# A change to a kernel

A Trainium2 kernel in raw Bass. Each change is traced through the code before it is run; then its result is given, and at the end why.

## The inputs

From the reference program:

~~~python
D_MODEL = 1024
BATCH = 1
SEQ = 1024
DEPTH = 1
ATTN_HEADS = 8
KV_HEADS = 2
Q_PER_KV = ATTN_HEADS // KV_HEADS
HEAD_DIM = 64
D_ATTN = ATTN_HEADS * HEAD_DIM
D_KV = KV_HEADS * HEAD_DIM
WINDOW = 128
BLOCK = 128
NUM_BUCKETS = 32
MAX_DISTANCE = 128
D_SSM = 512
SSM_GROUP = 16
N_SSM_GROUPS = D_SSM // SSM_GROUP
SSM_STATE = 64
N_DIRS = 2
N_BRANCHES = 2
EPS = 1e-6
NEG_INF = -1e30
D_IN = D_ATTN + 2 * D_KV + D_ATTN + 2 * D_SSM + N_BRANCHES * D_MODEL
SPLITS = (D_ATTN,
          D_ATTN + D_KV,
          D_ATTN + 2 * D_KV,
          2 * D_ATTN + 2 * D_KV,
          2 * D_ATTN + 2 * D_KV + D_SSM,
          2 * D_ATTN + 2 * D_KV + 2 * D_SSM)
GRID_W = 64
CTX_LEN = 256
D_RWKV = 512
D_CONV = 512
RWKV_HEAD = 64
RWKV_HEADS = D_RWKV // RWKV_HEAD
CONV_WIDTH = 3
LORA_W = 64
LORA_A = 64
LORA_G = 128
N_EXPERTS = 16
EC_CAPACITY = 2
D_EXPERT = 1024
NORM_EPS = 1e-6
GN_EPS = 64e-5
RWKV_COLS = 3 * D_RWKV + LORA_W + LORA_A + LORA_G
CONV_COLS = 3 * D_CONV
def setup_inputs(seed=0):
    out = dict(first_inputs(seed))
    for name, value in second_inputs(seed + 1).items():
        if name != "x":
            out[name + "_2"] = value
    return out
def setup_inputs(seed=0):
    import zlib
    import numpy as np
    out = dict(_drawn_inputs(seed))
    spreads = {}
    factors = {'norm_gain': 8.0,
     'b_gate': 8.0,
     'attn_sink': 8.0,
     'rel_bias_table': 2.845,
     'ssm_a_re': 64.0,
     'ssm_a_im': 40.56,
     'ssm_log_dt': 40.432,
     'ssm_b_re': 54.728,
     'ssm_b_im': 53.576,
     'ssm_c_re': 53.4,
     'ssm_c_im': 53.264,
     'b_glu': 8.0,
     'ctx_2': 16.882,
     'c_ctx_2': 23.427,
     'norm1_g_2': 5.202,
     'norm2_g_2': 35.408,
     'w_lora_up_2': 64.0,
     'a0_2': 2.703,
     'k_k_2': 43.808,
     'k_a_2': 4.899,
     'gn_g_2': 180.909,
     'gn_b_2': 200.0,
     'final_g_2': 7.427,
     'w0_2': 3.311}
    for name, (base, spread) in spreads.items():
        noise = np.random.default_rng([zlib.crc32(name.encode()), seed]).standard_normal(out[name].shape)
        drawn = base * np.exp(spread * noise) if base else spread * noise
        out[name] = __import__('jax').numpy.asarray(drawn.astype(out[name].dtype))
    for name, factor in factors.items():
        out[name] = (out[name] * factor).astype(out[name].dtype)
    return out
~~~

## The kernel

This version passes the check below. Parts that the changes do not touch are left out, as marked.

~~~python
import concourse.bass as bass
from concourse import mybir
from concourse.alu_op_type import AluOpType as ALU
from contextlib import ExitStack
from itertools import product
f32 = mybir.dt.float32
u32 = mybir.dt.uint32
f32r = mybir.dt.float32r
ACT = mybir.ActivationFunctionType
AX = mybir.AxisListType
ds = bass.ds
P = 128
S = 1024
D = 1024
KD = D // P
NB = S // P
# ... lines 17 to 21 left out
CT = 8
NCH = S // CT
PG = 8
PASSES = GN // PG
GP = PG // 2
class Own:
    def __init__(self, eng, sem, i=0, per=0):
        self.eng, self.sem, self.i, self.per, self.n = eng, sem, i, per, 0
# ... lines 30 to 41 left out
def spread(ap, axis, n):
    ap = ap.unsqueeze(axis)
    shape = list(ap.shape)
    shape[axis] = n
    return ap.to_broadcast(shape)
class Phase:
    def __init__(self, nc, name):
        self.nc, self.name, self.ctx, self.sems, self.at = nc, name, ExitStack(), [], {}
# ... lines 50 to 57 left out
        self.at[name] = (self.nc.sbuf_base + 31) // 32 * 32
        return self.ctx.enter_context(self.nc.sbuf_tensor(f"{self.name}_{name}", shape, dt))
    def over(self, name, shape, dt, offset):
        return self.nc.alloc_sbuf_tensor_at(f"{self.name}_{name}", shape, dt, offset=offset)
    def ps(self, name, shape):
        return self.ctx.enter_context(self.nc.psum_tensor(f"{self.name}_{name}", shape, f32))
    def sem(self, name):
        self.sems.append(self.nc.alloc_semaphore(f"{self.name}_{name}"))
        return self.sems[-1]
# ... lines 67 to 76 left out
def project_main(nc, T, I, parts, pj, rot, kept, w, w_loaded):
    DG, BLOCKS = 2 * GP, PJ_N - PJ_FREE
# ... lines 79 to 105 left out
        summed, evacuated = [q["summed0"], q["summed1"]], [q["evacuated0"], q["evacuated1"]]
# ... lines 107 to 356 left out
def attention(nc, T, I, pj, hT, uc, trow_dram, sinks):
    W, KEYS, ITS = I["onehot"].shape[1], 3 * P, 2 * NB
# ... lines 359 to 365 left out
        row = ph.sb("row", [8, W])
# ... lines 367 to 389 left out
        flat = lambda m: m.rearrange("p b x -> p (b x)")
# ... lines 391 to 552 left out
def s5(nc, T, uc, I, yT, pj, rot, kept, branch, ahead):
    DG = 2 * GP
    W = 2 * DG * NCH
    with Phase(nc, "s5") as ph:
# ... lines 557 to 561 left out
        part = ph.sb("part", [P, DG, NCH])
# ... lines 563 to 590 left out
        with nc.Block() as block:
# ... lines 592 to 625 left out
            def _(pool):
# ... lines 627 to 629 left out
                def decays(a):
                    if a >= 2:
                        pool.wait_ge(q["scanned"], 4 * a - 4)
                    for i, d in enumerate(sides):
                        dg = slice(a * DG + i * GP, a * DG + (i + 1) * GP)
                        to = dec[:, a % 2, d, 1:] if i == 0 else dec[:, a % 2, d, 0:NCH - 1]
# ... lines 636 to 646 left out
            def _(act):
# ... lines 648 to 660 left out
                def outputs(a):
# ... lines 662 to 664 left out
                    to = yg[:].rearrange("p t (g b) c -> p b g t c", b=2)
                    for b in range(2):
                        nc.scalar.activation(to[:, b], pB[:, b, :].rearrange("p (g t c) -> p g t c", t=CT, c=GC), ACT.Gelu_apprx_tanh).then_inc(q["gelu_done"], 1)
                def turned(a):
                    act.wait_ge(q["y_back"], a + 1)
                    to = yT[:, a, :].rearrange("p (n t) -> p t n", t=CT)
# ... lines 671 to 693 left out
            def _(pe):
# ... lines 695 to 739 left out
                def back(a):
# ... lines 741 to 767 left out
            def _(dve):
# ... lines 769 to 772 left out
                flat = lambda m: m.rearrange("p d n -> p (d n)")
                for a in range(PASSES):
# ... lines 775 to 787 left out
                    for r in range(2):
                        to, src, f = (flat(m[:, 0:GP]) for m in (ma[:, r], ws[:, r], dec[:, a % 2]))
                        V.tensor_tensor_scan(to, f, src, 0.0, ALU.mult, ALU.add).then_inc(q["scanned"], 1)
                        to, src, f = (flat(m[:, GP:DG])[:, ::-1] for m in (ma[:, r], ws[:, r], dec[:, a % 2]))
# ... lines 792 to 800 left out
                    V.tensor_tensor(x[:, 0, :, 1:NCH + 1], ws[:, 0], mb[:, 1], ALU.subtract).then_inc(q["x_ready"], 1)
                    V.tensor_tensor(x[:, 1, :, 1:NCH + 1], ws[:, 1], mb[:, 0], ALU.add).then_inc(q["x_ready"], 1)
# ... lines 803 to 953 left out
def out_norm(nc, name, parts, w_dram, split, x_dram, gain, y_dram, n_dram):
    wh, wl = split
    with Phase(nc, name) as ph:
        w = ph.sb("w", [P, 4, D])
        row = ph.sb("row", [P, D])
        sh = ph.sb("sh", [P, 2, KD, P], f32r)
        sl = ph.sb("sl", [P, 2, KD, P], f32r)
        xt = ph.sb("xt", [P, 2, D])
# ... lines 962 to 1082 left out
def first_norm(nc, T, I, hT, gain, parts, ring, mod_dram, rest, first_w, first_w_loaded):
    with Phase(nc, "n1") as ph:
        xt = ph.sb("xt", [P, 4, D])
# ... lines 1086 to 1099 left out
        rows = lambda m: slice(32 * m, 32 * m + 2)
# ... lines 1101 to 1248 left out
CTX = 256
TOK = CTX + S
# ... lines 1251 to 1253 left out
HP = 4
CK = 64
NCK = TOK // CK
CTX_CK = CTX // CK
GN_EPS = 64e-5
DECAY = 0.6065306597126334
def mixer_norms(nc, T, blocks, parts, mod_rows, n1_row, ab, constants):
    N, RAW = len(blocks), CTX // P
    with Phase(nc, "n2") as ph:
        xt = ph.sb("xt", [P, 4, D])
# ... lines 1264 to 1266 left out
        rows = ph.sb("rows", [2, 2 * D])
# ... lines 1268 to 1390 left out
def mixer_projections(nc, w_conv, w_rwkv, hT, taps, bx_dram, mu, cls, pT, c_cols, ada_w, ada_b, mod_dram):
    ORDER, NC = (1, 0, 2), 4
    CONV, TILES = 3 * NC, 3 * NC + RW_N
    cuts = [(0, CTX), (CTX, CTX + 512), (CTX + 512, TOK)]
    with Phase(nc, "sp") as ph:
# ... lines 1396 to 1404 left out
        one = ph.sb("one", [P, 1])
        spare = pT[:].rearrange("p j t -> p (j t)")
        AW, N_A = 8, 4 * KD
        aw = spare[:, 0:AW * 1024].rearrange("p (s m f) -> p s m f", m=2, f=512)
        part = spare[:, AW * 1024:AW * 1024 + 4096].rearrange("p (m f) -> p m f", f=512)
        mod = spare[:, AW * 1024 + 4096:AW * 1024 + 5120].rearrange("p (g f) -> p g f", f=512)
        row = lambda m: slice(32 * m, 32 * m + 1)
# ... lines 1412 to 1418 left out
        with nc.Block() as block:
            @block.sync
            def _(sp):
                def load(i):
                    if i:
                        sp.wait_ge(q["w_split"], i)
                    src = w_conv[i // 3, :, ORDER[i % 3]] if i < CONV else w_rwkv[i - CONV]
# ... lines 1426 to 1431 left out
                for i in range(TILES):
# ... lines 1433 to 1440 left out
                    if i == CONV + 3:
                        sp.wait_ge(q["added"], 2 * MC)
                        for m in range(MC):
                            to = mod_dram[0:1, 2 * D:6 * D].rearrange("o (g m f) -> o g m f", g=2, f=512)
# ... lines 1445 to 1461 left out
                def product(i, banks, cols):
                    for bank, (a, e) in zip(banks, cols):
                        for k in range(KD):
                            last = split_product(nc, acc[:, bank, 0:e - a], (wh[:, i % 2], wl[:, i % 2]), hT, k, slice(a, e), k == 0, k == KD - 1)
                    last.then_inc(q["summed"], 1)
# ... lines 1467 to 1493 left out
            def _(act):
                flat = lambda m: m.rearrange("p c n -> p (c n)")
# ... lines 1496 to 1585 left out
def rwkv_prepare(nc, T, I, pT, nkk, asum, ac_dram, bonus_dram):
# ... lines 1587 to 1590 left out
    with Phase(nc, "rp") as ph:
# ... lines 1592 to 1603 left out
        sums = ph.ps("sums", [P, 2, 512])
# ... lines 1605 to 1613 left out
        with nc.Block() as block:
# ... lines 1615 to 1722 left out
            def _(dve):
# ... lines 1724 to 1730 left out
                def scan(u):
# ... lines 1732 to 1736 left out
                    to, src = ac[:, s % 2, 1, b, 0:w], lw[:, u % 2, 0:w]
                    if d:
                        to, src = to[:, ::-1], src[:, ::-1]
# ... lines 1740 to 1755 left out
                def products(n):
                    c, b = piece(n)
                    x = own_x[c]
                    w, at = x.stop - x.start, slice(CTX + x.start, CTX + x.stop)
# ... lines 1760 to 1805 left out
def rwkv_chunks(nc, T, I, pT, nkk, ac_dram, y, ahead, weigh):
    LEVELS = 5
    with Phase(nc, "rc") as ph:
# ... lines 1809 to 1820 stand in the diff
            q.append(s)
            b = {}
            b["ar"] = ph.sb(f"ar{d}", [P, 2, HP, 2 * CK])
            b["bk"] = ph.sb(f"bk{d}", [P, 2, HP, 2, CK])
            b["near"] = ph.sb(f"near{d}", [P, 2, 2, 2, HP, CK])
            b["rows"] = ph.sb(f"rows{d}", [P, 2, HP, 2 * CK])
            b["uv"] = ph.sb(f"uv{d}", [P, 2, HP, CK])
            b["x"] = ph.sb(f"x{d}", [P, 2, HP, CK])
            for n in ("xt", "xi", "last_t"):
                b[n] = ph.sb(f"{n}{d}", [P, HP, CK])
            for n in ("e_neg", "tmp", "t1", "vst", "g", "sum", "S"):
                b[n] = ph.sb(f"{n}{d}", [P, HP, CK])
            e = ph.sb(f"e{d}", [P, HP, CK + 1])
            b["e_in"], b["e_out"] = (e[:, :, 1:], e[:, :, :CK]) if d == 0 else (e[:, :, :CK], e[:, :, 1:])
            b["one"], b["last"] = (e[:, :, 0:1], e[:, :, CK:]) if d == 0 else (e[:, :, CK:], e[:, :, 0:1])
# ... lines 1836 to 1843 stand in the diff
            return X[d][:].rearrange("p f (o s t) -> p f o s t", o=2, t=CK)
        def key_slots(d, c):
            m = t[d]["bk"][:, c % 2].rearrange("p (j a) b t -> p j (a b) t", a=2)
# ... lines 1847 to 1851 left out
        def part(bank, d):
            return bank[:, d * HP * CK:(d + 1) * HP * CK].rearrange("p (h t) -> p h t", t=CK)
        def paired(m):
            return m.rearrange("p (j f) t -> p j f t", f=2)
        def over(m):
            return spread(spread(m, 1, HP // 2), 2, 2)
        def at(c, d):
            if d == 0:
                return c * CK
            return (CTX if c < CTX_CK else TOK + CTX) - CK - c * CK
        def at_ac(c, d):
            return slice(at(c, d), at(c, d) + CK)
        def y_at(c, d):
            return (c * CK - CTX) if d == 0 else (TOK - CK - c * CK)
        def runs(c, first=0, end=NCK):
            return first <= c < end
        with nc.Block() as block:
# ... lines 1869 to 1885 left out
            def _(pool):
                G = nc.gpsimd
                def rows(m, c, d):
# ... lines 1889 to 1915 left out
                def k_raw(c, d, first=1):
                    if runs(c, first):
                        b, s = t[d], q[d]
                        pool.wait_ge(s["k_bias"], c + 1)
                        if c >= 2:
                            pool.wait_ge(joint["rows_done"], 2 * (c - 1))
                        G.tensor_tensor(key_slots(d, c)[1], halves(b["tmp"][:]), halves(rows(KB, c, d)), ALU.mult).then_inc(s["k_raw"], 1)
# ... lines 1923 to 1929 left out
                def a_scaled(c, d, first=1):
                    if runs(c, first):
                        b, s = t[d], q[d]
                        pool.wait_ge(s["decays"], 2 * c + 2)
                        if c >= 2:
                            pool.wait_ge(joint["g_done"], c - 1)
                        G.tensor_tensor(b["ar"][:, c % 2, :, 0:CK], nkk[:, :, at(c, d):at(c, d) + CK], b["e_out"], ALU.mult).then_inc(s["a_scaled"], 1)
                def r_scaled(c, d, first=1):
                    if runs(c, first):
                        b, s = t[d], q[d]
                        pool.wait_ge(s["decays"], 2 * c + 2)
# ... lines 1941 to 1947 stand in the diff
                        b, s = t[d], q[d]
                        if c:
                            pool.wait_ge(joint["v_done"], c)
                        G.tensor_copy(halves(b["vst"][:])[:, :, ::-1], halves(rows(VB, c, d))).then_inc(s["v_staged"], 1)
                def state(c, d):
                    if runs(c, end=NCK - 1):
# ... lines 1954 to 1956 left out
                        pool.wait_ge(s["state"], c + 1)
                        G.tensor_tensor(b["S"][:], b["sum"][:], b["e_end"][:, c % 2].to_broadcast([P, HP, CK]), ALU.mult).then_inc(s["state"], 1)
# ... lines 1959 to 1969 left out
                for k in range(NCK + 4):
# ... lines 1971 to 1991 left out
            def _(act):
                A = nc.scalar
                def decay_out(c, d):
                    if runs(c):
# ... lines 1996 to 2000 left out
                        A.activation(b["e_neg"][:], b["ac"][:, c % 2, 1], ACT.Exp, scale=DECAY).then_inc(s["decays"], 1)
                def decay_in(c, d):
                    if runs(c):
# ... lines 2004 to 2008 left out
                        A.activation(b["e_in"], b["ac"][:, c % 2, 1], ACT.Exp, scale=-DECAY).then_inc(s["decays"], 1)
                def kept(c, d):
                    if runs(c):
                        b, s = t[d], q[d]
                        act.wait_ge(s["decays"], 2 * c + 2)
                        if c >= 2:
                            act.wait_ge(s["state"], c)
                        A.activation(b["e_end"][:, c % 2], b["last"], ACT.Copy).then_inc(s["kept"], 1)
# ... lines 2017 to 2029 stand in the diff
                        if c:
                            act.wait_ge(joint["u_done"], c)
# ... lines 2032 to 2039 stand in the diff
                        act.wait_ge(joint["u_done"], c + 1)
                        own = halves2(t[d]["uv"][side])[:, :, :, e, :]
                        A.activation(own, W[side, :, 2 * d * CK:2 * (d + 1) * CK].rearrange("p f (j t) -> p f j t", t=CK), ACT.Copy).then_inc(q[d]["u_ready"], 1)
                def key_rows(c, d, j):
                    if runs(c, end=NCK - 1):
                        act.wait_ge(joint["rows_done"], 2 * c + j + 1)
                        own = t[d]["rows"][:, c % 2, 2 * j:2 * j + 2].rearrange("p h t -> p (h t)")
                        A.activation(own, Z[:, d * HP * CK:(d + 1) * HP * CK], ACT.Copy).then_inc(q[d]["rows_ready"], 1)
                def v_rows(c, d, e):
                    if runs(c):
                        side = slice(e * CK, (e + 1) * CK)
                        act.wait_ge(joint["v_done"], c + 1)
                        if c:
                            act.wait_ge(joint["s_done"], c)
                        if c > CTX_CK:
                            act.wait_ge(joint["y_crossed"], c - CTX_CK)
                        own = halves2(t[d]["uv"][side])[:, :, :, 1 - e, :]
                        A.activation(own, part(Z, d)[side].rearrange("p (j f) t -> p f j t", f=2), ACT.Copy).then_inc(q[d]["v_rows"], 1)
                act.wait_ge(cleared, 6)
                for k in range(NCK + 2):
# ... lines 2060 to 2063 left out
                    filled(k - 1, 1)
                    v_rows(k - 2, 1, 0)
                    v_rows(k - 2, 1, 1)
                    v_rows(k - 2, 0, 0)
# ... lines 2068 to 2079 stand in the diff
                    decay_in(k, 1)
                    factored(k - 1, 1, 1)
                    factored(k - 1, 0, 1)
                    key_rows(k - 1, 0, 0)
# ... lines 2084 to 2092 left out
            def _(dve):
                V = nc.vector
                def first_factors():
                    b, s = t[1], q[1]
                    tk = slice(at(0, 1), at(0, 1) + CK)
# ... lines 2098 to 2106 left out
                    V.tensor_tensor(b["tmp"][:], b["tmp"][:], spread(ka[:, 1], 2, CK), ALU.add).then_inc(s["k_bias"], 1)
# ... lines 2108 to 2112 left out
                    V.tensor_tensor(b["ar"][:, 0, :, 0:CK], nk, b["e_out"], ALU.mult).then_inc(s["a_scaled"], 1)
                    V.tensor_tensor(b["ar"][:, 0, :, CK:], pT[:, RB:RB + HP, tk], b["e_in"], ALU.mult).then_inc(s["r_scaled"], 1)
                    dve.wait_ge(s["k_raw"], 1)
                    V.tensor_tensor(own_k, own_k, e_neg, ALU.mult).then_inc(s["k_scaled"], 1)
                def first(c, d):
                    if runs(c):
                        b, s = t[d], q[d]
                        dve.wait_ge(joint["firsts_done"], c + 1)
                        dve.wait_ge(s["filled"], c + 1)
                        V.copy_predicated(paired(b["x"][:, c % 2]), over(T.level[d][0][:].bitcast(u32)), crossed(d)).then_inc(s["x_ready"], 1)
                def masked(c, d):
                    if runs(c):
                        b, s = t[d], q[d]
                        dve.wait_ge(s["low_done"], c + 1)
                        for f in range(2):
                            to = b["near"][:, c % 2, f].rearrange("p o (j a) t -> p o j (a t)", a=2)
                            V.tensor_tensor(to, near(d)[:, f].rearrange("p o (j a) t -> p o j (a t)", a=2), spread(T.masks[d][:], 2, 2), ALU.mult).then_inc(s["near_ready"], 1)
                def advanced(c, d, l):
# ... lines 2131 to 2137 stand in the diff
                        if l == 0:
                            dve.wait_ge(s["x_ready"], c + 1)
                            if c:
# ... lines 2141 to 2174 stand in the diff
                    if runs(c, end=NCK - 1):
                        b, s = t[d], q[d]
                        dve.wait_ge(joint["s_done"], c + 1)
                        V.tensor_tensor(paired(b["sum"][:]), crossed(d), paired(b["S"][:]), ALU.add).then_inc(s["summed"], 1)
                for d in range(2):
                    V.memset(t[d]["one"], 1.0).then_inc(cleared, 1)
                for d in range(2):
                    V.memset(t[d]["S"][:], 0.0).then_inc(cleared, 1)
                    V.tensor_copy(t[d]["last_t"][:], spread(T.ident2[:], 1, HP)).then_inc(cleared, 1)
# ... lines 2184 to 2186 left out
                for d in range(2):
                    dve.sem_inc(q[d]["state"], 1)
                    dve.sem_inc(q[d]["y_added"], 1)
                for k in range(NCK + 3):
# ... lines 2191 to 2195 left out
                    last_factor(k - 2, 0)
                    summed(k - 3, 1)
                    summed(k - 3, 0)
                    first(k - 1, 1)
# ... lines 2200 to 2215 stand in the diff
                    turned(k - 1, 0, 2)
                    advanced(k - 1, 1, 2)
                    turned(k - 1, 1, 3)
                    advanced(k - 1, 0, 2)
# ... lines 2220 to 2224 left out
            @block.tensor
            def _(pe):
                M = nc.tensor.matmul
# ... lines 2228 to 2237 stand in the diff
                        f = c ^ s ^ d
                        k, at = slice(f * CK, (f + 1) * CK), (2 * d + j) * CK
                        last = M(W[c * CK:(c + 1) * CK, f, at:at + CK], l(t[d], j, f, c)[k], r(t[d], j, f, c)[k], start=True, stop=True)
                    return last
                def stacked(l):
# ... lines 2243 to 2253 stand in the diff
                        pair = slice(2 * j, 2 * j + 2)
                        last = nc.tensor.transpose(out[:, pair].rearrange("p h t -> p (h t)"), m[:, pair].rearrange("p h t -> p (h t)"), T.ident[:])
                    return last
                def each(name, count):
                    for d in range(2):
                        pe.wait_ge(q[d][name], count)
                def firsts(c):
                    if runs(c):
                        each("b_scaled", c + 1)
                        each("a_scaled", c + 1)
                        if c >= 2:
                            each("summed", c - 1)
                        crossing(lambda b, j, f, a: b["ar"][:, c % 2, 2 * j + a, 0:CK], lambda b, j, f, a: b["bk"][:, c % 2, 2 * j + a, a]).then_inc(joint["firsts_done"], 1)
                def lower(c, d):
                    if runs(c):
# ... lines 2269 to 2273 left out
                        if c:
                            pe.wait_ge(s["t1_ready"], LEVELS * c)
                            pe.wait_ge(s["near_ready"], 2 * c)
                        for h, f in product(range(HP), range(2)):
                            k = slice(f * CK, (f + 1) * CK)
                            last = M(near(d)[:, f, :, h], b["bk"][k, sl, h].rearrange("p a t -> p (a t)"), b["ar"][k, sl, h].rearrange("p (o t) -> p o t", o=2), start=True, stop=True)
                        last.then_inc(s["low_done"], 1)
                def chained_x(c, d, l):
                    if runs(c):
                        b, s = t[d], q[d]
                        if l == 0:
                            pe.wait_ge(s["near_ready"], 2 * c + 2)
# ... lines 2286 to 2333 stand in the diff
                            each("rows_ready", 2 * c + 1)
                        else:
                            each("k_scaled", c + 1)
                            if c:
                                each("v_rows", 2 * c)
                        for d, h in product(range(2), range(2)):
                            at = (2 * d + h) * 2 * CK
                            last = nc.tensor.transpose(Z[:, at:at + 2 * CK], t[d]["bk"][:, c % 2, 2 * j + h].rearrange("p a t -> p (a t)"), T.ident[:])
                        last.then_inc(joint["rows_done"], 1)
                def v_rows(c):
                    if runs(c):
                        each("v_staged", c + 1)
                        if c < NCK - 1:
                            each("rows_ready", 2 * c + 2)
                        else:
                            each("v_rows", 2 * c)
                        for d in range(2):
                            last = turned(part(Z, d), t[d]["vst"])
                        last.then_inc(joint["v_done"], 1)
                def state(c):
                    if runs(c, end=NCK - 1):
# ... lines 2355 to 2375 stand in the diff
                    advanced(k - 1, 1, 1)
                    advanced(k - 1, 0, 1)
                    solved(k - 2)
# ... lines 2379 to 2386 left out
                    state(k - 2)
# ... lines 2388 to 2391 left out
def rwkv_output(nc, T, I, pT, y, bonus_dram, bonus, bx_dram, xmid, mod_dram, split, ow, ow_loaded, xm, row):
    wh, wl = split
    halves = [slice(0, 512), slice(512, 1024)]
    with Phase(nc, "ro") as ph:
# ... lines 2396 to 2417 left out
        with nc.Block() as block:
# ... lines 2419 to 2475 left out
                def product(u):
                    b, h = u // 2, u % 2
                    pe.wait_ge(q["s_lo"], b + 1)
                    if u >= 3:
                        pe.wait_ge(q["evacuated"], u - 2)
                    for k in range(4):
                        if u == 0:
                            pe.wait_ge(q["w_lo"], k + 1)
                        nc.tensor.matmul(prod[:, u % 3, :], sh[:, b % 2, k, :], wh[:, 4 + k, halves[h]], start=(k == 0), stop=False)
                        nc.tensor.matmul(prod[:, u % 3, :], sh[:, b % 2, k, :], wl[:, 4 + k, halves[h]], start=False, stop=False)
                        last = nc.tensor.matmul(prod[:, u % 3, :], sl[:, b % 2, k, :], wh[:, 4 + k, halves[h]], start=False, stop=(k == 3))
                    last.then_inc(q["product"], 1)
# ... lines 2488 to 2539 left out
            def _(act):
                A = nc.scalar.activation
# ... lines 2542 to 2605 left out
            def _(dve):
                V = nc.vector
                def rows(h):
# ... lines 2609 to 2715 left out
def out_scored(nc, T, I, aT, split, xm, mod_dram, y_dram, h_dram, scores):
    wh, wl = split
    KA = 4
    with Phase(nc, "o2") as ph:
# ... lines 2720 to 2723 left out
        part = ph.sb("part", [P, 2, P])
# ... lines 2725 to 2796 left out
                def product(b, k):
                    if k == 0:
                        pe.wait_ge(q["s_lo"], b + 1)
                        if b >= 2:
                            pe.wait_ge(q["added"], b - 1)
                    for h in range(2):
                        n = slice(h * 512, (h + 1) * 512)
                        nc.tensor.matmul(acc[:, b % 2, h, :], sh[:, b % 2, k, :], wh[:, k, n], start=(k == 0), stop=False)
                        nc.tensor.matmul(acc[:, b % 2, h, :], sh[:, b % 2, k, :], wl[:, k, n], start=False, stop=False)
                        last = nc.tensor.matmul(acc[:, b % 2, h, :], sl[:, b % 2, k, :], wh[:, k, n], start=False, stop=(k == KA - 1))
                    if k == KA - 1:
                        last.then_inc(q["summed"], 1)
# ... lines 2809 to 3020 left out
        T.ones_bd, T.mean_bd = (b2.sb(n, [P, P]) for n in ("ones_bd", "mean_bd"))
        T.ident2 = b2.sb("ident2", [P, CK])
        T.masks = [b2.sb(f"masks{d}", [P, 2, 2 * CK]) for d in range(2)]
        T.level = [[b2.sb(f"level{d}{l}", [P, CK]) for l in range(6)] for d in range(2)]
# ... lines 3025 to 3061 left out
NE = 16
# ... lines 3063 to 3068 left out
def route(nc, T, I, scores, chosen, weight, ahead):
    with Phase(nc, "rt") as ph:
# ... lines 3071 to 3081 left out
        both = ph.sb("both", [SIDES, CAP])
# ... lines 3083 to 3094 left out
        with nc.Block() as block:
# ... lines 3096 to 3146 left out
            def _(dve):
                V = nc.vector
                me = Own(dve, q["own"])
                most, total, inverse = (per_token[:, i] for i in range(3))
# ... lines 3151 to 3212 left out
def experts(nc, T, I, h_dram, x2, gate_row, chosen, weight, raw, w_loaded, load_part):
    with Phase(nc, "ex") as ph:
# ... lines 3215 to 3222 left out
        row = ph.sb("row", [P, D])
        o = ph.sb("o", [P, 2, D])
        at = ph.sb("at", [P, NE], u32)
# ... lines 3226 to 3228 left out
        X = ph.ps("X", [P, KD, P])
# ... lines 3230 to 3269 left out
                def product(acc, ah, al, n, s, j):
                    pe.wait_ge(q["w_lo"], n + 1)
                    for kk in range(KP):
                        k = KP * j + kk
                        for h in range(2):
                            c = slice(h * 512, (h + 1) * 512)
                            nc.tensor.matmul(acc[:, c], ah[:, k, :], wh[:, s, kk, c], start=(k == 0), stop=False)
                            nc.tensor.matmul(acc[:, c], ah[:, k, :], wl[:, s, kk, c], start=False, stop=False)
                            last = nc.tensor.matmul(acc[:, c], al[:, k, :], wh[:, s, kk, c], start=False, stop=(k == KD - 1))
                    last.then_inc(q["used"], 1)
# ... lines 3280 to 3404 left out
        row = ph.sb("row", [P, D])
# ... lines 3406 to 3449 left out
def build(nc, A, out):
    I = A
    T = Constants()
    with Phase(nc, "all") as top:
        T.ident = top.sb("ident", [P, P])
# ... lines 3455 to 3457 left out
        mod_dram = nc.dram_tensor("mod", [2, 6 * D], f32).ap()
# ... lines 3459 to 3465 left out
        with Phase(nc, "ew") as ew:
            raw = ew.sb("raw", [P, RING, KP, D])
            w_loaded = [ew.sem(f"w_loaded{s}") for s in range(RING)]
            def load_part(sp, n):
                mat, x, k = part_of(n)
                src = I[("exp_gate", "exp_up", "exp_down")[mat]]
# ... lines 3472 to 3494 left out
def layout(x):
# ... lines 3496 to 3524 left out
    two = {n[:-2]: x[n][0] if x[n].shape[0] == 1 and n != "c_2" else x[n] for n in x if n.endswith("_2")}
# ... lines 3526 to 3531 left out
    part = np.arange(P)
# ... lines 3533 to 3554 left out
    same = (r // CK == c // CK)
# ... lines 3556 to 3565 left out
def kernel(**inputs):
# ... lines 3567 to 3571 left out
    A = {n: nc.dram_tensor(f"in_{n}", a.shape, f32, kind="ExternalInput").ap() for n, a in arrays.items()}
# ... lines 3573 to 3576 left out
~~~

## The check

Each version is built for the chip and then run in the instruction-level simulator with its race detector on. The run must end, and the outputs must be finite and agree with the reference within bounds. A version can fail by a data race, a semaphore race, a deadlock, NaN or inf, wrong values, a read of memory that it has not written, or a refusal by the build. The simulator fills memory that was never written with NaN and refuses most reads of bytes that still belong to an earlier tile.

## Change 1, to the kernel above

~~~diff
--- before.py
+++ after.py
@@ -1809,12 +1809,12 @@
         q, t = [], []
         ka = ph.sb("ka", [P, 2, HP])
         names = ("decays", "kept", "v_staged", "low_done", "near_ready", "filled", "x_ready", "rows_ready", "v_rows",
-                 "t1_done", "t1_ready", "xp_done", "xt_next", "x_next", "inverse", "g_copied", "g_ready", "u_ready", "y_added", "summed", "state",
+                 "t1_done", "t1_ready", "xp_done", "xt_next", "x_next", "inverse", "g_ready", "u_ready", "y_added", "summed", "state",
                  "b_raw", "b_scaled", "k_gain", "k_bias", "k_raw", "k_scaled", "a_scaled", "r_scaled")
         ka_loaded, ka_made, cleared = ph.sem("ka_loaded"), ph.sem("ka_made"), ph.sem("cleared")
-        joint = {n: ph.sem(n) for n in ("firsts_done", "xi_done", "g_crossed", "g_done", "u_done", "y_done", "y_crossed", "s_done", "rows_done", "v_done")}
+        joint = {n: ph.sem(n) for n in ("firsts_done", "xi_done", "g_done", "u_done", "y_crossed", "s_done", "rows_done", "v_done")}
         X = [ph.ps(f"chain{d}", [P, 2, 512]) for d in range(2)]
-        Z, V_, W = ph.ps("rows", [P, 512]), ph.ps("own_half", [P, 512]), ph.ps("crossing", [P, 2, 512])
+        Z, W = ph.ps("rows", [P, 512]), ph.ps("crossing", [P, 2, 512])
         for d in range(2):
             s = {n: ph.sem(f"{n}{d}") for n in names}
             s["loaded"] = [ph.sem(f"loaded{d}{i}") for i in range(2)]
@@ -1836,8 +1836,8 @@
             b["e_end"] = ph.sb(f"e_end{d}", [P, 2, HP, 1])
             b["ac"] = ph.sb(f"ac{d}", [P, 2, 2, HP, CK])
             t.append(b)
-        def chained(d, bank):
-            return X[d][:, bank, 0:HP * CK].rearrange("p (h t) -> p h t", t=CK)
+        def chained(d):
+            return X[d][:, :, 0:2 * CK].rearrange("p j (f t) -> p j f t", t=CK)
         def crossed(d, w=CK):
             return W[:, :, d * 2 * w:(d + 1) * 2 * w].rearrange("p f (j t) -> p j f t", t=w)
         def near(d):
@@ -1941,7 +1941,7 @@
                         if c >= 2:
                             pool.wait_ge(s["low_done"], c - 1)
                         if c >= CTX_CK + 2:
-                            pool.wait_ge(joint["y_done"], c - 1 - CTX_CK)
+                            pool.wait_ge(joint["y_crossed"], c - 1 - CTX_CK)
                         G.tensor_tensor(b["ar"][:, c % 2, :, CK:], rows(RB, c, d), b["e_in"], ALU.mult).then_inc(s["r_scaled"], 1)
                 def v_staged(c, d):
                     if runs(c):
@@ -2017,13 +2017,13 @@
                 def filled(c, d):
                     if runs(c):
                         if c >= 2:
-                            act.wait_ge(q[d]["xt_next"], LEVELS * (c - 1))
+                            act.wait_ge(q[d]["xt_next"], 3 * LEVELS * (c - 1))
                             act.wait_ge(q[d]["t1_done"], LEVELS * (c - 1))
                         A.activation(t[d]["x"][:, c % 2], spread(T.ident2[:], 1, HP), ACT.Copy, scale=-1.0).then_inc(q[d]["filled"], 1)
                 def factored(c, d, l):
                     if runs(c):
                         act.wait_ge(q[d]["t1_done"], LEVELS * c + l + 1)
-                        A.activation(t[d]["t1"][:], chained(d, 0), ACT.Copy).then_inc(q[d]["t1_ready"], 1)
+                        A.activation(paired(t[d]["t1"][:]), chained(d), ACT.Copy).then_inc(q[d]["t1_ready"], 1)
                 def inverse(c, d):
                     if runs(c):
                         act.wait_ge(joint["xi_done"], c + 1)
@@ -2032,8 +2032,8 @@
                         A.activation(paired(t[d]["xi"][:]), crossed(d), ACT.Copy).then_inc(q[d]["inverse"], 1)
                 def right_side(c, d):
                     if runs(c):
-                        act.wait_ge(joint["g_crossed"], c + 1)
-                        A.activation(paired(t[d]["g"][:]), crossed(d)[:, :, ::-1], ACT.Copy).then_inc(q[d]["g_copied"], 1)
+                        act.wait_ge(joint["g_done"], c + 1)
+                        A.activation(paired(t[d]["g"][:]), crossed(d)[:, :, ::-1], ACT.Copy).then_inc(q[d]["g_ready"], 1)
                 def solved(c, d, e):
                     if runs(c):
                         side = slice(e * CK, (e + 1) * CK)
@@ -2068,12 +2068,12 @@
                     v_rows(k - 2, 0, 1)
                     decay_out(k, 1)
                     kept(k - 1, 0)
+                    inverse(k - 2, 0)
+                    inverse(k - 2, 1)
                     right_side(k - 2, 1)
                     decay_out(k, 0)
                     decay_in(k, 0)
                     right_side(k - 2, 0)
-                    inverse(k - 2, 0)
-                    inverse(k - 2, 1)
                     factored(k - 1, 1, 0)
                     factored(k - 1, 0, 0)
                     kept(k - 1, 1)
@@ -2131,7 +2131,7 @@
                     if runs(c):
                         b, s = t[d], q[d]
                         dve.wait_ge(s["xp_done"], (LEVELS - 1) * c + l + 1)
-                        V.copy_predicated(b["x"][:, c % 2], spread(T.level[d][l + 1][:].bitcast(u32), 1, HP), chained(d, 1)).then_inc(s["x_next"], 1)
+                        V.copy_predicated(paired(b["x"][:, c % 2]), over(T.level[d][l + 1][:].bitcast(u32)), chained(d)).then_inc(s["x_next"], 1)
                 def turned(c, d, l):
                     if runs(c):
                         b, s = t[d], q[d]
@@ -2141,34 +2141,26 @@
                                 dve.wait_ge(joint["xi_done"], c)
                         else:
                             dve.wait_ge(s["x_next"], (LEVELS - 1) * c + l)
-                        V.transpose(b["xt"][:].rearrange("p h t -> p (h t)"), b["x"][:, c % 2].rearrange("p h t -> p (h t)")).then_inc(s["xt_next"], 1)
+                        def flat(m):
+                            return m.rearrange("p h t -> p (h t)")
+                        near_half, far_half = slice(0, 2), slice(2, 4)
+                        V.transpose(flat(b["xt"][:, near_half]), flat(b["x"][:, c % 2, near_half])).then_inc(s["xt_next"], 1)
+                        for p in range(2):
+                            src, to = slice(p * CK, (p + 1) * CK), slice((1 - p) * CK, (2 - p) * CK)
+                            V.transpose(flat(b["xt"][to, far_half]), flat(b["x"][src, c % 2, far_half])).then_inc(s["xt_next"], 1)
                 def last_factor(c, d):
                     if runs(c):
                         b, s = t[d], q[d]
                         dve.wait_ge(s["t1_done"], LEVELS * c + LEVELS)
                         if c:
                             dve.wait_ge(joint["xi_done"], c)
-                        V.copy_predicated(b["last_t"][:], spread(T.level[d][LEVELS][:].bitcast(u32), 1, HP), chained(d, 0)).then_inc(s["t1_ready"], 1)
-                def right_side(c, d):
-                    if runs(c):
-                        b, s = t[d], q[d]
-                        dve.wait_ge(joint["g_done"], c + 1)
-                        dve.wait_ge(s["g_copied"], c + 1)
-                        V.tensor_tensor(b["g"][:], part(V_, d), b["g"][:], ALU.add).then_inc(s["g_ready"], 1)
-                def outputs_of_state(c, d):
-                    if runs(c, CTX_CK):
-                        n = c - CTX_CK
-                        dve.wait_ge(joint["y_done"], n + 1)
-                        for o in range(2):
-                            dve.wait_ge(q[o]["y_added"], 2 * n + 1)
-                        yv = y[:, :, y_at(c, d):y_at(c, d) + CK]
-                        V.tensor_tensor(yv, part(V_, d), yv, ALU.add).then_inc(q[d]["y_added"], 1)
+                        V.copy_predicated(paired(b["last_t"][:]), over(T.level[d][LEVELS][:].bitcast(u32)), chained(d)).then_inc(s["t1_ready"], 1)
                 def outputs(c, d):
                     if runs(c, CTX_CK):
                         n = c - CTX_CK
                         dve.wait_ge(joint["y_crossed"], n + 1)
                         for o in range(2):
-                            dve.wait_ge(q[o]["y_added"], 2 * n + 2)
+                            dve.wait_ge(q[o]["y_added"], n + 1)
                         yv = y[:, :, y_at(c, d):y_at(c, d) + CK]
                         V.tensor_tensor(paired(yv), crossed(d), paired(yv), ALU.add).then_inc(q[d]["y_added"], 1)
                 def summed(c, d):
@@ -2200,16 +2192,12 @@
                     first(k - 1, 0)
                     masked(k - 1, 1)
                     masked(k - 1, 0)
-                    right_side(k - 2, 0)
-                    right_side(k - 2, 1)
                     turned(k - 1, 1, 0)
                     advanced(k - 1, 1, 0)
                     turned(k - 1, 1, 1)
                     turned(k - 1, 0, 0)
                     advanced(k - 1, 0, 0)
                     turned(k - 1, 0, 1)
-                    outputs_of_state(k - 2, 0)
-                    outputs_of_state(k - 2, 1)
                     advanced(k - 1, 1, 1)
                     turned(k - 1, 1, 2)
                     advanced(k - 1, 0, 1)
@@ -2228,10 +2216,14 @@
                 def each_head(d):
                     for j, s, c in product(range(HP // 2), range(2), range(2)):
                         yield j, c ^ s ^ d, c
-                def diagonal(d, bank, l, r):
-                    for h, p in product(range(HP), range(2)):
-                        k = slice(p * CK, (p + 1) * CK)
-                        last = M(chained(d, bank)[k, h], l(h, p)[k], r[k, h], start=True, stop=True)
+                def quarters():
+                    for f, j, p in product(range(2), range(HP // 2), range(2)):
+                        yield 2 * j + f, j, f, p, p ^ j
+                def chain(d, back, l, r):
+                    for h, j, f, p, o in quarters():
+                        frm, to = (o, p) if back else (p, o)
+                        k = slice(frm * CK, (frm + 1) * CK)
+                        last = M(chained(d)[to * CK:(to + 1) * CK, j, f], l(h, p)[k], r[k, h], start=True, stop=True)
                     return last
                 def crossing(l, r):
                     for j, s, d, c in product(range(HP // 2), range(2), range(2), range(2)):
@@ -2243,11 +2235,6 @@
                     for j, e, d, f in product(range(HP // 2), range(2), range(2), range(2)):
                         at = (2 * d + j) * CK
                         last = M(W[f * CK:(f + 1) * CK, e, at:at + CK], *l(t[d], f, j, e), start=True, stop=True)
-                    return last
-                def staying(bank, l, r):
-                    for h, d, c in product(range(HP), range(2), range(2)):
-                        k = slice(c * CK, (c + 1) * CK)
-                        last = M(part(bank, d)[k, h], l(t[d])[k, h], r(t[d])[k, h], start=True, stop=True)
                     return last
                 def turned(out, m):
                     for j in range(HP // 2):
@@ -2286,48 +2273,53 @@
                             pe.wait_ge(s["x_ready"], c + 1)
                         else:
                             pe.wait_ge(s["x_next"], (LEVELS - 1) * c + l)
-                        diagonal(d, 0, lambda h, p: b["near"][:, c % 2, h % 2, 0, h - h % 2 + p], b["x"][:, c % 2]).then_inc(s["t1_done"], 1)
+                        chain(d, False, lambda h, p: b["near"][:, c % 2, h % 2, 0, h - h % 2 + p], b["x"][:, c % 2]).then_inc(s["t1_done"], 1)
                 def advanced(c, d, l):
                     if runs(c):
                         b, s = t[d], q[d]
                         pe.wait_ge(s["t1_ready"], LEVELS * c + l + 1)
-                        pe.wait_ge(s["xt_next"], LEVELS * c + l + 1)
-                        diagonal(d, 1, lambda h, p: b["xt"][:, h], b["t1"]).then_inc(s["xp_done"], 1)
+                        pe.wait_ge(s["xt_next"], 3 * (LEVELS * c + l + 1))
+                        chain(d, True, lambda h, p: b["xt"][:, h], b["t1"]).then_inc(s["xp_done"], 1)
                 def inverted(c):
                     if runs(c):
                         each("t1_ready", LEVELS * c + LEVELS)
-                        each("xt_next", LEVELS * c + LEVELS)
-                        each("g_copied", c + 1)
+                        each("xt_next", 3 * LEVELS * (c + 1))
+                        each("x_ready", min(c + 2, NCK))
+                        if c:
+                            each("summed", c)
                         crossing(lambda b, j, f, a: b["last_t"][:, 2 * j + a], lambda b, j, f, a: b["xt"][:, 2 * j + a]).then_inc(joint["xi_done"], 1)
                 def right_side(c):
                     if runs(c):
                         each("near_ready", 2 * c + 2)
                         each("v_rows", 2 * c + 2)
-                        each("x_ready", min(c + 2, NCK))
-                        if c:
-                            each("summed", c)
-                        crossing(lambda b, j, f, a: b["near"][:, c % 2, a, 0, 2 * j + 1 - f], lambda b, j, f, a: b["uv"][:, a, 2 * j + 1 - f]).then_inc(joint["g_crossed"], 1)
-                def right_side_of_state(c):
-                    if runs(c):
                         each("state", c + 1)
-                        if c > CTX_CK:
-                            each("y_added", 2 * (c - CTX_CK))
-                        elif c:
-                            each("g_ready", c)
-                        staying(V_, lambda b: b["ar"][:, c % 2, :, 0:CK], lambda b: b["S"]).then_inc(joint["g_done"], 1)
+                        each("inverse", c + 1)
+                        for j, s in product(range(HP // 2), range(2)):
+                            tiles = [(d, r, r ^ s ^ d, slice((2 * d + j) * CK, (2 * d + j + 1) * CK)) for d, r in product(range(2), range(2))]
+                            for d, r, f, at in tiles:
+                                b, k = t[d], slice(f * CK, (f + 1) * CK)
+                                M(W[r * CK:(r + 1) * CK, f, at], b["near"][k, c % 2, r, 0, 2 * j + 1 - f], b["uv"][k, r, 2 * j + 1 - f], start=True, stop=False)
+                            for d, r, f, at in tiles:
+                                b, k, h = t[d], slice(r * CK, (r + 1) * CK), 2 * j + 1 - f
+                                last = M(W[k, f, at], b["ar"][k, c % 2, h, 0:CK], b["S"][k, h], start=False, stop=True)
+                        last.then_inc(joint["g_done"], 1)
                 def solved(c):
                     if runs(c):
                         each("g_ready", c + 1)
                         each("inverse", c + 1)
-                        crossing(lambda b, j, f, a: b["xi"][:, 2 * j + a], lambda b, j, f, a: b["g"][:, 2 * j + a]).then_inc(joint["u_done"], 1)
+                        crossing(lambda b, j, f, a: b["xi"][:, 2 * j + (a ^ j)], lambda b, j, f, a: b["g"][:, 2 * j + a]).then_inc(joint["u_done"], 1)
                 def outputs(c):
                     if runs(c, CTX_CK):
                         each("u_ready", 2 * c + 2)
-                        stacked(lambda b, f, j, e: (b["uv"][:, f, 2 * j + e], b["near"][:, c % 2, f, 1, 2 * j + e])).then_inc(joint["y_crossed"], 1)
-                def outputs_of_state(c):
-                    if runs(c, CTX_CK):
-                        each("g_ready", c + 1)
-                        staying(V_, lambda b: b["S"], lambda b: b["ar"][:, c % 2, :, CK:]).then_inc(joint["y_done"], 1)
+                        for j, d in product(range(HP // 2), range(2)):
+                            b, at = t[d], slice((2 * d + j) * CK, (2 * d + j + 1) * CK)
+                            for e, f in product(range(2), range(2)):
+                                k, h = slice(f * CK, (f + 1) * CK), 2 * j + e
+                                M(W[k, e, at], b["S"][k, h], b["ar"][k, c % 2, h, CK:], start=True, stop=False)
+                            for e, f in product(range(2), range(2)):
+                                k, h = slice(f * CK, (f + 1) * CK), 2 * j + e
+                                last = M(W[k, e, at], b["uv"][:, f, h], b["near"][:, c % 2, f, 1, h], start=False, stop=True)
+                        last.then_inc(joint["y_crossed"], 1)
                 def key_rows(c, j):
                     if runs(c, end=NCK - 1):
                         if j:
@@ -2355,21 +2347,19 @@
                         each("u_ready", 2 * c + 2)
                         each("rows_ready", 2 * c + 2)
                         if c >= CTX_CK:
-                            each("y_added", 2 * (c - CTX_CK) + 3)
+                            each("y_added", c - CTX_CK + 2)
                         stacked(lambda b, f, j, e: (b["rows"][:, c % 2, 2 * j + e, f * CK:(f + 1) * CK], b["uv"][:, f, 2 * j + e])).then_inc(joint["s_done"], 1)
                 for k in range(NCK + 2):
                     chained_x(k - 2, 0, 4)
                     firsts(k - 1)
                     lower(k - 1, 1)
                     lower(k - 1, 0)
-                    right_side(k - 2)
                     inverted(k - 2)
                     chained_x(k - 1, 1, 0)
-                    right_side_of_state(k - 2)
+                    right_side(k - 2)
                     chained_x(k - 1, 0, 0)
                     advanced(k - 1, 1, 0)
                     advanced(k - 1, 0, 0)
-                    outputs_of_state(k - 2)
                     chained_x(k - 1, 1, 1)
                     chained_x(k - 1, 0, 1)
                     key_rows(k - 1, 0)
~~~

### Trace

1. Hunks in order.
- Names: `g_copied`, `g_crossed`, `y_done` and PSUM `V_` are removed.
- `chained(d)`: from one bank of `X[d]` to 2 banks × 128 columns.
- Pool `r_scaled`: waits `y_crossed`.
- ACT: `filled` waits 3×; `factored` uses the paired view; `right_side` gives `g_ready`; `inverse` moves before `right_side`.
- DVE: `advanced` and `last_factor` use paired views; `turned` makes three transposes; `right_side` and `outputs_of_state` are removed; `y_added` is recounted.
- PE: `diagonal` becomes `chain`; `staying` is removed; `inverted`, `right_side`, `solved` and `outputs` are rewritten; the `state` wait and the call order change.

2. Shapes. `chained(d)` is [128, j=2, f=2, 64] with bank = j. `paired(x)` is [128,2,2,64], and `over(level)` is the same. PSUM shrinks by one bank: X 4, Z 1, W 2.

3. Is the chain algebra right with swapped far heads? Forward: h=2j+f, `frm=p`, `to=p^j`. For j=0 the half stays; for j=1 half 0 goes to half 1, so `t1[to]` holds the factor of half p. `near[..][k=p]` and `x[k=p]` are unchanged sources. Back: `frm=o`, `to=p`, reading `xt[o,h]` and `t1[o,h]`. For heads 2 and 3, `turned` writes `xt[1-p]` from `x[p]`, so both operands belong to original half p and the result lands in half p of x. Consistent.

4. Are the transposes legal? The Trainium skill's vector page says VectorE transposes 32×32 blocks only. Levels 0..4 keep x within diagonal blocks up to 32, and the final combination is in `last_t`; the old call relied on the same block structure. The new pieces are [128,128], [64,128] and [64,128], all multiples of 32, each with one input, so no two-input quadrant hazard arises.

5. `inverted`: W[c half, f] takes head 2j+c, stored half f. `inverse` gives `xi[c half, 2j+f]`. For j=1, stored half f is original half 1-f. `solved` reads `xi[f half, 2j+(c^j)]`: for j=1 the slot bit is 1-c, original half c, head 2+f. It meets `g[f half, 2j+c]`, head 2+f half c. For j=0 nothing changes. Correct.

6. `last_t` starts as `ident2` in both halves. The same level entries are overwritten each chunk, after `xi_done >= c`. The contents of `T.level` are left out; the old code already used these masks on both halves.

7. `right_side` accumulation. Does one start clear another open group? For s=0 the tiles (d,r,f) are (0,0,0), (0,1,1), (1,0,1), (1,1,0); the (r,f) pairs are all different. For s=1: (0,0,1), (0,1,0), (1,0,0), (1,1,1); again different. Each start clears bank f on half r only, and the four closing matmuls come before the next starts. Every addition meets set bits.

8. Values of g: the old copy put W[c,f] at slot 2j+1-f and then added `ar·S` for that head and half. The new second matmul uses `h = 2j+1-f`, k=r and the same output. Same sum.

9. Row tiles: in W bank f, the first matmul comes from row half f and the second from row half r. With s=0, bank 1 half 0 is written from row half 1 and, four matmuls later, from row half 0; the next start there (s=1, first tile) follows two matmuls after that. The skill's PSUM page says that different row tiles writing one bank × quadrant at once collide on silicon. The old code kept row half f to bank f. It also says matmuls start and complete in program order. All are on one queue and accumulate in order, so the value is right if in-order execution is modelled; whether the check models PE-against-PE overlap is not settled by the printed lines. This stays a risk.

10. `outputs`: for each (j,d), four starts cover distinct (e,f). Then `uv[:, f, h]` with K=128 adds into the same W[f half,e]. Both terms match the old `part(V_)[k,h]` and `stacked` entries. Sound.

11. W reuse in trip k, c=k-2. `firsts(k-1)` is read by DVE `first`; `inverted` waits `x_ready >= k`, and at k=21 this is min(21,20)=20. It also waits `summed >= c`. `right_side` waits `inverse >= c+1`. `solved` waits `g_ready` for both d, `outputs` waits `u_ready >= 2c+2`, and `state` waits `y_added`. Each W reader is finished before the next writer.

12. `y_added`: initial 1. At n=0 DVE waits 1, and each d goes to 2. `state` waits `c-CTX_CK+2` = 2 at c=4, met. At c=18 it waits 16 = 1+15, met. The last chunk has no `state`. Within a chunk the two y slices do not coincide: c·64-256 = 1216-64c has no integer solution.

13. X banks are now shared by both products. `advanced` overwrites after `t1_ready` (the read finished); `chained_x` at l≥1 overwrites after `x_next`; at l=0 it waits `near_ready` 2c+2 and `x_ready`. `lower` waits `t1_ready >= 5c`, covering `last_factor`. Every overwrite has its wait.

14. `xt_next` gives 3 per turn: `advanced` at c=0,l=0 waits 3; `inverted` waits 15(c+1), 300 at c=19; `filled` at c=2 waits 15, the end of chunk 0. These match.

15. Removed waits. `g` is rewritten by ACT `right_side` without its own `u_done` wait, but `inverse(c)` for both d now precedes it and waits `u_done >= c`. S: Pool `state(c)` has hidden waits, but its DVE feeder `summed` waits `s_done`, behind `right_side` and `outputs` on PE. `ar`: `a_scaled` waits `g_done >= c-1`, and `r_scaled` waits `y_crossed >= c-1-CTX_CK`, exactly chunk c-2.

16. Deadlock? ACT in trip k waits `xi_done` before `g_done`; PE issues `inverted`, `chained_x(k-1,1,0)`, `right_side`. The middle one needs `near_ready` and `x_ready`, from DVE work ahead of `turned`; `filled(k-1,1)` is ahead of ACT `inverse`. `turned(k-1,1,0)` waits `xi_done >= k-1`, from `inverted(k-2)`. `state >= c+1` at c=0 is the initial 1, later Pool's `state(k-3)`. No cycle in the printed lines; `decay_out` waits are left out.

17. Weighing: algebra, bits, counts and orders close. The riskiest new access is the accumulation into W from a second row half; `start=True` on four distinct (r,f) pairs followed by `start=False` on the same queue closes its values, leaving the row-tile overlap as a doubt. The forecast is a pass, with a PSUM conflict as the main alternative.

Verdict before the run: it passes the check (chance of passing: 73 in 100).

### Result

The version failed with a data race.

~~~text
PsumBankConflict: PSUM bank conflict (core 0): PE WRITE(rc_crossing) and the earlier PE WRITE(rc_crossing) both use PSUM bank 6, partitions 0-31, and nothing orders them: the earlier instruction is PE instruction #5349 and engine PE is only synchronized with PE instructions through #5338. PSUM collision: two Tensor Engine matmuls from different row tiles (stationary operands at SBUF partitions 64 and 0, tiling mode 64x64) write the same PSUM bank quadrant (partitions 0-63 and 0-63) without ordering. The PE array runs different row tiles of one tiling mode concurrently; on trn2 this is NRT error 1004 (PSUM_COLLISION) at 4 or more fp32 columns per matmul and silently wrong sums at 1-2 columns.
Prior Instruction I-14981 :  PE Matmult out=[dt.float32@rc_crossing_set+640:[[1024, 64], [1, 64]]] in=[dt.float32@rc_uv1_set+32768:[[512, 64], [1, 64]], dt.float32@rc_near1_set+131072:[[2048, 64], [1, 64]]] start_tensor_calc=True stop_tensor_calc=False tile_size=(64, 64) tile_position=(64, 0) 
Current Instruction I-14985 :  PE Matmult out=[dt.float32@rc_crossing_set+640:[[1024, 64], [1, 64]]] in=[dt.float32@rc_S1_set:[[256, 64], [1, 64]], dt.float32@rc_ar1_set:[[1024, 64], [1, 64]]] start_tensor_calc=False stop_tensor_calc=True tile_size=(64, 64) tile_position=(0, 0) 
~~~

## Trying a fix

Step 9 named this fault: I-14981 reads `uv1` at partition 64 (f=1), I-14985 reads `S1` at partition 0 (r=0), both into bank 6. The repair needs PE completion between the row tiles; reversing the term order at odd `s` also orders successive batches.

~~~diff
--- before.py
+++ after.py
@@ -1813,5 +1813,5 @@
                  "b_raw", "b_scaled", "k_gain", "k_bias", "k_raw", "k_scaled", "a_scaled", "r_scaled")
         ka_loaded, ka_made, cleared = ph.sem("ka_loaded"), ph.sem("ka_made"), ph.sem("cleared")
-        joint = {n: ph.sem(n) for n in ("firsts_done", "xi_done", "g_done", "u_done", "y_crossed", "s_done", "rows_done", "v_done")}
+        joint = {n: ph.sem(n) for n in ("firsts_done", "xi_done", "g_begun", "g_done", "u_done", "y_crossed", "s_done", "rows_done", "v_done")}
         X = [ph.ps(f"chain{d}", [P, 2, 512]) for d in range(2)]
         Z, W = ph.ps("rows", [P, 512]), ph.ps("crossing", [P, 2, 512])
@@ -2297,10 +2297,14 @@
                         for j, s in product(range(HP // 2), range(2)):
                             tiles = [(d, r, r ^ s ^ d, slice((2 * d + j) * CK, (2 * d + j + 1) * CK)) for d, r in product(range(2), range(2))]
-                            for d, r, f, at in tiles:
-                                b, k = t[d], slice(f * CK, (f + 1) * CK)
-                                M(W[r * CK:(r + 1) * CK, f, at], b["near"][k, c % 2, r, 0, 2 * j + 1 - f], b["uv"][k, r, 2 * j + 1 - f], start=True, stop=False)
-                            for d, r, f, at in tiles:
-                                b, k, h = t[d], slice(r * CK, (r + 1) * CK), 2 * j + 1 - f
-                                last = M(W[k, f, at], b["ar"][k, c % 2, h, 0:CK], b["S"][k, h], start=False, stop=True)
+                            for i, of_state in enumerate((s == 1, s == 0)):
+                                if i:
+                                    last.then_inc(joint["g_begun"], 1)
+                                    pe.wait_ge(joint["g_begun"], 4 * c + 2 * j + s + 1)
+                                for d, r, f, at in tiles:
+                                    b, h = t[d], 2 * j + 1 - f
+                                    row = r if of_state else f
+                                    k = slice(row * CK, (row + 1) * CK)
+                                    left, right = (b["ar"][k, c % 2, h, 0:CK], b["S"][k, h]) if of_state else (b["near"][k, c % 2, r, 0, h], b["uv"][k, r, h])
+                                    last = M(W[r * CK:(r + 1) * CK, f, at], left, right, start=(i == 0), stop=(i == 1))
                         last.then_inc(joint["g_done"], 1)
                 def solved(c):
~~~

Each batch of four opens on distinct bank halves, signals `g_begun`, and waits before the other row tiles add. The next batch begins with the term that ended the last one, so its row tiles match. The count rises by four per chunk: 4c+2j+s+1 is exact. The main risk is `outputs`, where a 64-row matmul is followed by a 128-row one: the message names only tiles of one mode, so that should stand. Chance of passing: 77 in 100.

The patched version passed the check.

The pass confirms that the four `g_begun` waits per chunk order the two row tiles, and that the alternated terms need no wait between batches; the patched version was not run on a chip. The patch cures the fault and keeps the accumulation into `W`. It gives up PE overlap across each wait, also for the tiles with r equal to f, which had no conflict. `outputs` passed unmended.

## Why change 1 failed

The deciding rule stands in the message and on the Trainium skill's PSUM page: two matmuls from different row tiles of one tiling mode may not write one bank quadrant at the same time, and software must order them.

Before the change, no product with the state `S` entered `W`. `staying` wrote such products to `V_`, each half from its own row half, and DVE added them with `part(V_, d)`.

A chip can be harmed too: these matmuls have 64 fp32 columns, and where two such writes overlap the error comes at 4 or more.

The trace in hindsight. Step 9 found the exact place and named the rule, then leaned on "matmuls start and complete in program order" and left the overlap unsettled. Step 17 used "the same queue" to close only the values and kept the overlap as a doubt, yet forecast a pass. Its claim that the "orders close" was false, since no wait ordered the two row tiles. Completion in order does not keep two row tiles from writing together; the collision rule is the specific one.

The two `k` slices, `f * CK` and `r * CK`, with no wait between them, were enough to decide before the run.

Step 7's bit argument is correct but bears only on values. Step 3 checked the algebra of `chain` and not its row tiles. They are safe: each half of bank j is written from one row half, forward and back. Step 10 did not ask the same of `outputs`, where the opening matmuls into half f come from row half f and the closing ones span all 128 rows. The patched version keeps both.

To carry over. When a change lets two matmuls write one PSUM bank quadrant, whether into the same columns or others, compare the start partitions of both matmuls' operands. If they lie in different row tiles of one tiling mode, PE queue order is not enough: a wait or an explicit drain must put the second after the first's completion.
